# A change to a kernel

A Trainium2 kernel in raw Bass. Each change is traced through the code before it is run; then its result is given, and at the end why.

## The inputs

From the reference program:

~~~python
D_MODEL = 1024
BATCH = 1
SEQ = 256
DEPTH = 2
N_A_LAYERS = DEPTH // 2
N_B_LAYERS = DEPTH - N_A_LAYERS
PLE_DIM = 256
D_FF = 2816
EPS = 1e-6
N_SUBNORMS = 8
MLSTM_HEADS = 4
MLSTM_DV = D_MODEL // MLSTM_HEADS
MLSTM_DK = MLSTM_DV // 2
MLSTM_CHUNK = 128
MLSTM_QK_W = MLSTM_HEADS * MLSTM_DK
MLSTM_IN = 2 * MLSTM_QK_W + 2 * D_MODEL + 2 * MLSTM_HEADS
DIFF_HEAD_DIM = 64
DIFF_HEADS = D_MODEL // (2 * DIFF_HEAD_DIM)
Q_BLOCK = 128
DEPTH_2 = 1
N_HEADS = 16
HEAD_DIM = 64
ATTN_WIDTH = N_HEADS * HEAD_DIM
MOBA_BLOCK = 256
MOBA_TOPK = 3
MOBA_QBLOCK = 32
SSD_EXPAND = 2
SSD_INNER = SSD_EXPAND * D_MODEL
SSD_HEAD_DIM = 64
SSD_HEADS = SSD_INNER // SSD_HEAD_DIM
SSD_GROUPS = 8
SSD_STATE = 128
SSD_CONV = 4
SSD_CHUNK = 256
SSD_GN = SSD_GROUPS * SSD_STATE
SSD_CONV_CH = SSD_INNER + 2 * SSD_GN
PEER_HEADS = 8
PEER_NKEYS = 128
PEER_EXPERTS = PEER_NKEYS * PEER_NKEYS
PEER_QDIM = 256
PEER_TOPK = 16
PEER_TBLOCK = 128
N_BRANCH = 2
DEPTH_3 = 1
CHUNK = 64
D_RNN = 1280
def setup_inputs(seed=0):
    out = dict(first_inputs(seed))
    for name, value in second_inputs(seed + 1).items():
        if name != "x":
            out[name + "_2"] = value
    for name, value in third_inputs(seed + 2).items():
        if name != "x":
            out[name + "_3"] = value
    return out
def setup_inputs(seed=0):
    import zlib
    import numpy as np
    out = dict(_drawn_inputs(seed))
    spreads = {}
    factors = {'norm1_g_2': 6.719,
     'q_norm_g_2': 8.0,
     'k_norm_g_2': 8.0,
     'conv_b_2': 7.612,
     'd_skip_2': 28.792,
     'ssd_norm_g_2': 8.0,
     'norm2_g_2': 8.0,
     'w_peer_q_2': 3.027,
     'peer_keys1_2': 3.084,
     'peer_keys2_2': 3.102,
     'peer_u_2': 3.336,
     'peer_v_2': 3.048,
     'mix_norm_post_3': 16.594,
     'conv_a_b_3': 4.171,
     'b_rg_a_3': 64.0,
     'b_rg_x_3': 64.0,
     'b_merge_3': 64.0,
     'ffn_norm_post_3': 17.246,
     'conv_f_b_3': 26.649,
     'mix_norm_pre_3': 3.971,
     'ffn_norm_pre_3': 3.968}
    for name, (base, spread) in spreads.items():
        noise = np.random.default_rng([zlib.crc32(name.encode()), seed]).standard_normal(out[name].shape)
        drawn = base * np.exp(spread * noise) if base else spread * noise
        out[name] = jnp.asarray(drawn.astype(out[name].dtype))
    for name, factor in factors.items():
        out[name] = (out[name] * factor).astype(out[name].dtype)
    return out
~~~

## The kernel

This version passes the check below. Parts that the changes do not touch are left out, as marked.

~~~python
import math
from functools import partial
from contextlib import ExitStack
import numpy as np
import concourse.bass as bass
from concourse import mybir
F32 = mybir.dt.float32
F32R = mybir.dt.float32r
BF16 = mybir.dt.bfloat16
U32 = mybir.dt.uint32
ALU = mybir.AluOpType
ACT = mybir.ActivationFunctionType
AX = mybir.AxisListType
# ... lines 14 to 28 left out
COL = {}
# ... lines 30 to 46 left out
class Queues:
    def __init__(self):
        self.q = {e: [] for e in "TVSGD"}
        self.last = {e: None for e in "TVSGD"}
# ... lines 51 to 67 left out
        self.last[eng] = tok
# ... lines 69 to 85 left out
    def number(self):
        asked = set()
        for e in "TVSGD":
            for _, waits, _ in self.q[e]:
# ... lines 90 to 98 left out
def program(nc, d, out, mem, specs, ctx):
    known = len(specs)
    P = Queues()
    (raw, halves, AR, part_at, XH, XL, XF, cols, ident, identb, iota, mask, st, xsel, ps, spill) = mem
# ... lines 103 to 106 left out
    def T(fn, *w):
        return P.op("T", fn, w)
    def V(fn, *w, link=True):
        return P.op("V", fn, w, link)
    def S(fn, *w, link=True):
        return P.op("S", fn, w, link)
    def G(fn, *w, link=True):
        return P.op("G", fn, w, link)
    def dma(sem, o, i, *w, eng="D"):
        if sem not in counts:
            counts[sem] = 0
            names.append(sem)
# ... lines 119 to 123 left out
    vt = Later()
    vt.memset = later(nc.vector.memset)
    vt.tensor_copy = later(nc.vector.tensor_copy)
    vt.tensor_scalar = later(nc.vector.tensor_scalar)
    vt.tensor_single_scalar = later(nc.vector.tensor_single_scalar)
    vt.tensor_tensor = later(nc.vector.tensor_tensor)
    vt.scalar_tensor_tensor = later(nc.vector.scalar_tensor_tensor)
    vt.tensor_tensor_scan = later(nc.vector.tensor_tensor_scan)
    vt.tensor_reduce = later(nc.vector.tensor_reduce)
    vt.reciprocal = later(nc.vector.reciprocal)
    vt.bn_stats = later(nc.vector.bn_stats)
    vt.bn_aggr = later(nc.vector.bn_aggr)
    vt.max = later(nc.vector.max)
    vt.max_index = later(nc.vector.max_index)
    vt.match_replace = later(nc.vector.match_replace)
    sc = Later()
    sc.activation = later(nc.scalar.activation)
    gp = Later()
    gp.tensor_tensor = later(nc.gpsimd.tensor_tensor)
    gp.tensor_scalar = later(nc.gpsimd.tensor_scalar)
    mm = later(nc.tensor.matmul)
    transpose = later(nc.tensor.transpose)
    def ar(off, *shape):
        n = int(np.prod(shape))
        v = AR[:, off:off + n]
        if len(shape) == 2:
            v = v.rearrange("p (a b) -> p a b", b=shape[1])
        if len(shape) == 3:
            v = v.rearrange("p (a b c) -> p a b c", b=shape[1], c=shape[2])
        if len(shape) == 4:
            v = v.rearrange("p (a b c d) -> p a b c d", b=shape[1], c=shape[2], d=shape[3])
        return v
    def pair(off, n, lo=None):
        return tuple(part_at(o, n * 256)[:, :].rearrange("p (a b) -> p a b", b=256)
                     for o in (off, off + n * 256 if lo is None else lo))
    def col(name, i=0, w=1, p=None):
        o, _, pp = COL[name]
        return cols[0:(p or pp), o + i:o + i + w]
    def bc(ap, shape):
        return ap.broadcast_to(shape)
# ... lines 164 to 168 left out
    bg = [None, 0]
    def make_piece():
# ... lines 171 to 179 left out
        p, off, stride, a, b_ = pieces[i]
        src = raw[0:p, r, off:off + (a - 1) * stride + b_] if stride == b_ else \
            raw[0:p, r, 0:a * stride].rearrange("p (a b) -> p a b", b=stride)[:, :, off:off + b_]
        if stride == b_:
            src = src.rearrange("p (a b) -> p a b", b=b_)
        n = len(made) % NPIECE
        hi, lo = (halves[0:p, n, q, 0:a * b_].rearrange("p (a b) -> p a b", b=b_) for q in range(2))
        th = S(lambda: sc.activation(hi, src, ACT.Copy), raw_tok[r], piece_free[n], link=False)
        tl = V(lambda: vt.tensor_tensor(lo, src, hi.bitcast(F32), ALU.subtract), th, piece_free[n],
# ... lines 189 to 193 left out
    def chunk(dmas, pieces):
        if not known:
            order.extend((len(specs), i) for i in range(len(pieces)))
            specs.append((dmas, pieces))
        used[0] += len(pieces)
    def take():
        i = used[1]
        used[1] += 1
        while len(made) <= min(i + AHEAD, len(order) - 1):
            make_piece()
        for _ in range(bg[1]):
            if bg[0] is not None:
                bg[0] = advance(bg[0])
# ... lines 207 to 209 left out
    def advance(gen):
        for _ in gen:
            return gen
        return None
    def finish_bg():
        while bg[0] is not None:
            bg[0] = advance(bg[0])
    def split(hi, lo, src, *w):
        t = S(lambda: sc.activation(hi, src, ACT.Copy), w, link=False)
        return V(lambda: vt.tensor_tensor(lo, src, hi.bitcast(F32), ALU.subtract), t)
    bank_free = [None] * 8
    bank_n = [0]
    def bank():
        b = bank_n[0] % 8
        bank_n[0] += 1
        return b, bank_free[b]
    def free(b, *tok):
        bank_free[b] = list(tok)
    tc = dma("const", cols[:], d["cpack"])
    tc = dma("const", ident[:], d["kpack"][:, 0:128])
    tc = dma("const", iota[:], d["kpack"][:, 128:256])
    mst = ar(0, 256)
    tc = dma("const", mst, d["kpack"][:, 256:512])
    tx = dma("xin", x, d["x"].rearrange("b (j p) n -> p (b j) n", p=128))
    half = st[:, 0:16]
    V(lambda: vt.memset(half, -0.5))
# ... lines 236 to 239 left out
    X = (XH, XL)
    XN = ar(30720, 2, 1024)
# ... lines 242 to 251 left out
    def rstd(dst, ss, n, inv, *w):
        t = V(lambda: vt.tensor_scalar(ss, ss, inv, 1e-6, ALU.mult, ALU.add), *w)
# ... lines 254 to 258 left out
    def to_T(src, ncol, evac, *w):
        both = []
        for c in range(0, ncol, 2):
            b, fr = bank()
            t = None
            for cc in range(2):
                for j in range(2):
                    t = T(lambda: transpose(
                        ps[:, b, cc * 256 + j * 128:cc * 256 + j * 128 + 128],
                        src[:, j, (c + cc) * 128:(c + cc + 1) * 128], ident[:]), fr, w)
            e = drain(evac, [(c + cc, ps[:, b, cc * 256:cc * 256 + 256]) for cc in range(2)], t)
            free(b, e)
            both = (both + [e])[-2:]
        return both
    sums = [None]
    def square(j, h):
        i = 16 + 2 * j + h
        return lambda: sc.activation(XN[:, j, h * 512:(h + 1) * 512],
                                     x[:, j, h * 512:(h + 1) * 512], ACT.Square,
                                     accum_out=st[:, i:i + 1])
    def norm_x(*w):
        ts = sums[0]
        if ts is None:
            for j in range(2):
                for h in range(2):
                    ts = S(square(j, h), w, link=False)
# ... lines 285 to 291 left out
    def gain_T(dst, g, *w, src=None, n=8):
        hi, lo = dst
        src = XN if src is None else src
        toks = []
        for c in range(0, n, 2):
            b, fr = bank()
            for cc in range(2):
                for j in range(2):
                    t = T(lambda: transpose(
                        ps[:, b, cc * 256 + j * 128:cc * 256 + j * 128 + 128],
                        src[:, j, (c + cc) * 128:(c + cc + 1) * 128], ident[:]), fr, w)
            if g is None:
                ap = ps[:, b, :].rearrange("p (c t) -> p c t", t=256)
                ts = S(lambda: sc.activation(hi[:, c:c + 2, :], ap, ACT.Copy), t, link=False)
                tv = V(lambda: vt.tensor_tensor(lo[:, c:c + 2, :], ap,
                                                hi[:, c:c + 2, :].bitcast(F32), ALU.subtract), ts)
                toks += [tv, tv]
            else:
                for cc in range(2):
                    ap = ps[:, b, cc * 256:cc * 256 + 256]
                    ts = S(lambda: sc.activation(hi[:, c + cc, :], ap, ACT.Copy, scale=g(c + cc)),
                           t, link=False)
                for cc in range(2):
                    ap = ps[:, b, cc * 256:cc * 256 + 256]
                    tv = V(lambda: vt.scalar_tensor_tensor(
                        lo[:, c + cc, :], ap, g(c + cc), hi[:, c + cc, :].bitcast(F32),
                        ALU.mult, ALU.subtract), ts, link=False)
                    toks.append(tv)
            free(b, tv)
        return ByTile(toks)
    def tile_mms(out_, wp, acts, k0, a, first, last, waits, M=128):
        hi, lo, th, tl = wp
        xh, xl = acts
        fr, ta = waits
# ... lines 326 to 333 left out
    def projB(w, c0, nf, act, evac, ta, M=128, KT=8, p=128):
        F = 3 if M == 80 else 2
        for f in range(nf):
            if KT == 8 and f % F == 0:
                n = min(F, nf - f)
                chunk([(0, (8, n * M), w[:, c0 + f * M:c0 + (f + n) * M]
                        .rearrange("(k p) n -> p k n", p=128))],
                      [(128, g * M, n * M, 8, M) for g in range(n)])
            if KT == 16:
                chunk([(0, (16, M), w[:, c0 + f * M:c0 + (f + 1) * M]
                        .rearrange("(k p) n -> p k n", p=p))],
                      [(p, q * 8 * M, M, 8, M) for q in range(2)])
            if f % 2 == 0:
                b, fr = bank()
            o = f % 2 * 256
            for q in range(KT // 8):
                i, wp = take()
                t = tile_mms(ps[0:M, b, o:o + 256], wp, act, q * 8, 8, q == 0, q == KT // 8 - 1,
                             [fr, ta], M)
                give(i, t)
            if f % 2 == 1:
                free(b, evac(f - 1, 2, ps[0:M, b, :].rearrange("p (a t) -> p a t", t=256), t))
    def rows_mm(bs, wp, acts, k0, a, n, first, last, waits):
        hi, lo, th, tl = wp
# ... lines 358 to 372 left out
    def projA(w, c0, ncol, act, evac, ta, KT=8):
        for s0 in range(0, ncol, 512):
            bs = [bank() for _ in range(2)]
            for k0 in range(0, KT, 2):
                if k0 % 4 == 0:
                    n = min(4, KT - k0)
                    chunk([(0, (n, 512), w[k0 * 128:(k0 + n) * 128, c0 + s0:c0 + s0 + 512]
                            .rearrange("(k p) n -> p k n", p=128))],
                          [(128, q * 1024, 512, 2, 512) for q in range(n // 2)])
                i, wp = take()
                t = rows_mm(bs, wp, act, k0, 2, 512, k0 == 0, k0 == KT - 2, ta)
                give(i, t)
            for j in range(2):
                free(bs[j][0], evac(s0, j, ps[:, bs[j][0], :], t))
    def down(w, KT, act, ta, before=None, after=None):
# ... lines 388 to 404 left out
        i, (hi, lo, th, tl) = take()
        b, fr = bank()
# ... lines 407 to 412 left out
    def add_norm(src, name, factor, t, bs=None, more=True):
        gb, gv, tg = rows(name)
        ts = None
# ... lines 416 to 425 left out
        tr = V(lambda: vt.tensor_scalar(st[:, 24:26], st[:, 24:26], 1e-6, None, ALU.add))
        tr = G(lambda: gp.tensor_tensor(st[:, 26:28], st[:, 24:26], half[:, 0:2], ALU.pow), tr)
# ... lines 428 to 485 left out
        ta = gain_T(X, lambda c: col("ng", (l * 4 + 2 * i) * 8 + c), tn)
# ... lines 487 to 521 left out
    def mlstm(tx):
        tn = norm_x(tx)
        ta = gain_T(X, lambda c: col("ng", 8 + c), tn)
        w = d["mlstm_w_in"][0]
        qT, kT, oT = ar(0, 4, 256), ar(1024, 4, 256), ar(2048, 8, 256)
# ... lines 527 to 534 left out
        cc = ar(18432, 64)
# ... lines 536 to 566 left out
        tv = te[0]
        b, fr = bank()
# ... lines 569 to 578 left out
        for h in range(4):
# ... lines 580 to 585 left out
            S(lambda: sc.activation(wT[:, h, 0:256], ps[:, b, 0:256], ACT.Exp,
                                             bias=cc[:, h:h + 1]), t)
            t = S(lambda: sc.activation(wT[:, h, 256:384], ps[:, b, 256:384], ACT.Exp,
                                                 bias=cc[:, 4 + h:5 + h]))
# ... lines 590 to 604 left out
        for h in range(4):
            for j in range(2):
# ... lines 607 to 622 left out
                ts = S(lambda: sc.activation(
                    XN[:, j, h * 256:(h + 1) * 256], ym[:, j, h * 256:(h + 1) * 256], ACT.Square,
                    accum_out=cc[:, 40 + n:41 + n]), t)
        tr = rstd(cc[:, 48:56], cc[:, 40:48], 8, 1.0 / 256, ts)
# ... lines 627 to 631 left out
        def ev(c, ap, t):
            m = tmp[:, c % 4, :]
            t = V(lambda: vt.scalar_tensor_tensor(m, ap, col("hn", c), oT[:, c, :],
                                                  ALU.mult, ALU.mult), t, to)
            te[0] = split(ymT[0][:, c, :], ymT[1][:, c, :], m, t)
            return t
# ... lines 638 to 640 left out
    def ple(l, tx):
        tn = norm_x(tx)
        ta = gain_T(X, lambda c: col("ng", (l * 4 + 3) * 8 + c), tn)
# ... lines 644 to 648 left out
        def ev_e(c, j, ap, t):
            return S(lambda: sc.activation(eb[:, j, c:c + 512], ap, ACT.Copy), t, tn)
        gt = ar(4096, 2, 512)
        def ev_g(c, j, ap, t):
            t = S(lambda: sc.activation(gt[:, j, :], ap, ACT.Sigmoid), t, te[0])
            te[0] = V(lambda: vt.tensor_tensor(eb[:, j, c:c + 512], eb[:, j, c:c + 512],
                                               gt[:, j, :], ALU.mult), t)
            return t
        projA(d["w_ple_proj"][l], 0, 1024, pT, ev_e, [ta, tp], KT=2)
        projA(d["w_ple_gate"][l], 0, 1024, X, ev_g, ta)
        return add_norm(lambda j, h: eb[:, j, h * 512:(h + 1) * 512], f"g{l}7", 1.0, te[0])
    kS, vS = ar(20480, 8, 256), ar(22528, 2, 1024)
    def shared_kv(tn):
        kx = pair(16384, 8)
        ta = gain_T(kx, lambda c: col("kv", c), tn)
        def ev_k(f, n, ap, t):
            return S(lambda: sc.activation(kS[:, f:f + n, :], ap, ACT.Copy), t, link=False)
        def ev_v(c, j, ap, t):
            return S(lambda: sc.activation(vS[:, j, c:c + 512], ap, ACT.Copy), t)
        projB(d["w_kv"], 0, 8, kx, ev_k, ta)
        projA(d["w_kv"], 1024, 1024, kx, ev_v, ta)
# ... lines 670 to 685 stand in the diff
            tt = T(lambda: transpose(ps[:, b, i * 128:(i + 1) * 128],
                                                        D[:, i * 128:(i + 1) * 128], ident[:]),
                   fr, t)
        tt = V(lambda: vt.tensor_copy(dT, ps[:, b, 0:384]), tt, twar)
        free(b, tt)
        return tt
    def diff(tx):
        lam_init = 0.8 - 0.6 * math.exp(-0.3)
        tn = norm_x(tx)
        ta = gain_T(X, lambda c: col("ng", 5 * 8 + c), tn)
        qT = ar(0, 8, 256)
        o_ = ar(2048, 2, 1024)
        oT = pair(4096, 8)
        E = ar(8192, 2, 4, 384)
        dT = ar(11264, 2, 384)
        lam = ar(12288, 4, 64)
        sm = ar(12544, 64)
        tl = dma("lam", ar(12288, 256), d["rpack"][ROWS.index("misc"), 0:256].partition_broadcast(128),
                 tn, eng="G")
        V(lambda: vt.tensor_tensor(lam[:, 0:3:2, :], lam[:, 0:3:2, :], lam[:, 1:4:2, :], ALU.mult), tl)
        t = V(lambda: vt.tensor_reduce(sm[:, 0:2], lam[:, 0:3:2, :], AX.X, ALU.add))
# ... lines 707 to 763 stand in the diff
            t = V(lambda: vt.tensor_tensor(
                o_[:, j, :].rearrange("p (h v) -> p h v", v=128),
                o_[:, j, :].rearrange("p (h v) -> p h v", v=128),
                bc(sm[:, 32 + 8 * j:40 + 8 * j].unsqueeze(2), [128, 8, 128]), ALU.mult))
# ... lines 768 to 805 stand in the diff
        w = d["w_in_2"][0]
        C = 1024
        qt, kt = ar(0, 2, 1024), ar(2048, 2, 1024)
        vv = ar(4096, 2, 1024)
        qT, kT = ar(6144, 8, 256), ar(8192, 8, 256)
        dist = ar(10240, 384)
        sm = ar(10624, 128)
        Sb, E_, dT = ar(10752, 2, 384), ar(11520, 2, 384), ar(12288, 2, 384)
        yT = pair(13312, 8)
        tdist = dma("dist", dist, d["kpack"][:, 512:896], tn, eng="G")
# ... lines 816 to 818 left out
            return f
        def ev_v(c, j, ap, t):
            return S(lambda: sc.activation(vv[:, j, c:c + 512], ap, ACT.Copy), t)
        projA(w, 0, C, X, ev_qk(qt), ta)
        projA(w, C, C, X, ev_qk(kt), ta)
        tqk = P.last["V"]
# ... lines 825 to 857 stand in the diff
            s = Sb[:, h % 2, :]
            t = V(lambda: vt.scalar_tensor_tensor(s, dist, -slope, ps[:, b, 0:384],
                                                  ALU.mult, ALU.add), t, tdist, wS[h % 2])
            free(b, t)
            def rel(ts):
# ... lines 863 to 881 stand in the diff
        tmpc = ar(15360, 4, 256)
        rw = [AR[0:32, 23552 + 256 * i:23808 + 256 * i] for i in range(6)]
        dt, e_, r0, r1, ones, ac = rw
        cc = ar(25088, 256)
        L_ = ar(12288, 8, 384)
        cbs = ar(25344, 2, 384)
        b, t = small(w, 9216, 1, 32, X, ta)
        t = V(lambda: vt.tensor_scalar(dt, ps[0:32, b, 0:256], col("dtb"), None, ALU.add), t)
# ... lines 890 to 892 left out
        V(lambda: vt.scalar_tensor_tensor(dt, dt, 0.0, e_, ALU.max, ALU.add))
        t = S(lambda: sc.activation(cc[0:32, 255:256], col("al"), ACT.Exp))
        V(lambda: vt.tensor_scalar(cc[0:32, 255:256], cc[0:32, 255:256], -1.0, None, ALU.mult), t)
        V(lambda: vt.tensor_scalar(e_, dt, cc[0:32, 255:256], None, ALU.mult))
        V(lambda: vt.memset(ones, 1.0))
        t_row = V(lambda: vt.tensor_tensor_scan(ac, ones, e_, 0.0, ALU.mult, ALU.add))
        b, fr = bank()
        for i, r in enumerate((dt, ac)):
# ... lines 901 to 904 left out
        V(lambda: vt.tensor_copy(cc[:, 0:64], ps[:, b, 0:64]), t)
# ... lines 906 to 912 left out
        def conv(f, ap, t):
            m = tmpc[:, f % 4, :]
            t0 = S(lambda: sc.activation(m, ap, ACT.Identity, scale=col("cw", 3 * 32 + f),
                                         bias=col("cb", f)), t, tconv[f % 4])
            for s_ in (1, 2, 3):
                t1 = V(lambda: vt.scalar_tensor_tensor(
                    m[:, s_:256], ap[:, 0:256 - s_], col("cw", (3 - s_) * 32 + f), m[:, s_:256],
                    ALU.mult, ALU.add), t0)
            if f >= 16:
                dst = (BT if f < 24 else CT)[:, f % 8, :]
                tb[0] = S(lambda: sc.activation(dst, m, ACT.Silu), t1)
            else:
                pend.append((f, m, S(lambda: sc.activation(m, m, ACT.Silu), t1)))
            while pend and (len(pend) > 2 or f >= 16):
# ... lines 927 to 930 left out
        def xs_tile(f, m, t2):
# ... lines 932 to 935 left out
                       fr, t2)
            tb[1] = S(lambda: sc.activation(
                xs[:, :, f * 128:(f + 1) * 128],
                ps[:, b, 0:256].rearrange("p (j c) -> p j c", c=128), ACT.Copy), t3)
            free(b, tb[1])
            tconv[f % 4] = t3
# ... lines 942 to 949 stand in the diff
                xs[:, j, :].rearrange("p (h e) -> p h e", e=64),
                bc(cc[:, j * 32:j * 32 + 32].unsqueeze(2), [128, 32, 64]), ALU.mult), tb[1])
        gbi, gv, tg = rows("misc")
        for j in range(2):
            txs = V(lambda: vt.tensor_tensor(
                xs[:, j, :].rearrange("p (h e) -> p h e", e=64),
# ... lines 956 to 963 stand in the diff
            T(lambda: mm(ps[:, b, 0:256], BT[:, g, 0:128], CT[:, g, :],
                                  start=True, stop=True), fr, tb[0])
            t = T(lambda: mm(ps[:, b, 256:384], BT[:, g, 128:256], CT[:, g, 128:256],
                                      start=True, stop=True))
            cb = cbs[:, g % 2, :]
            tcb = V(lambda: vt.tensor_copy(cb, ps[:, b, 0:384]), t)
            free(b, tcb)
            toks = []
            for r in range(4):
                h = g * 4 + r
                b, fr = bank()
                sel = bc(ident[0:32, h:h + 1], [32, 128])
                T(lambda: mm(ps[:, b, 0:256], sel, ac, start=True, stop=False), fr, t_row)
                T(lambda: mm(ps[:, b, 0:256], identb[:], mkq2, start=False, stop=True))
                T(lambda: mm(ps[:, b, 256:384], sel, ac[:, 128:256],
                                          start=True, stop=False))
                t = T(lambda: mm(ps[:, b, 256:384], identb[:], mkq, start=False, stop=True))
                L = L_[:, h % 8, :]
                S(lambda: sc.activation(L[:, 0:256], ps[:, b, 0:256], ACT.Exp,
                                                      bias=cc[:, 64 + h:65 + h]), t, tcc, war_L[h % 8])
                t = S(lambda: sc.activation(L[:, 256:384], ps[:, b, 256:384], ACT.Exp,
                                                          bias=cc[:, 96 + h:97 + h]))
                free(b, t)
                toks.append((h, L, V(lambda: vt.tensor_tensor(L, L, cb, ALU.mult), t, tcb)))
            return toks
        todo = decays(0)
        for g in range(8):
# ... lines 991 to 994 left out
            for h, L, t in toks:
                o = (h % 4) * 64
                hs = slice(h * 64, h * 64 + 64)
# ... lines 998 to 1010 left out
            for j in range(2):
                ts = S(lambda: sc.activation(
                    XN[:, j, 0:256], xs[:, j, gs], ACT.Square,
                    accum_out=cc[:, 128 + j * 8 + g:129 + j * 8 + g]), t)
        tr = rstd(cc[:, 144:160], cc[:, 128:144], 16, 1.0 / 256, ts)
# ... lines 1016 to 1027 left out
        tt = ar(2048, 2, 2, 256)
        mx = pair(4096, 8)
# ... lines 1030 to 1045 left out
    def peer(tx):
        tn = norm_x(tx)
        ta = gain_T(X, lambda c: col("n2", c), tn)
# ... lines 1049 to 1051 left out
        qT = ar(B0, 16, 256)
# ... lines 1053 to 1060 left out
        tq = P.last["S"]
# ... lines 1062 to 1074 left out
        ts = t
# ... lines 1076 to 1207 left out
        before = None
# ... lines 1209 to 1246 left out
        tr = [None]
# ... lines 1248 to 1261 left out
    def mix3(tx):
        tn = norm_x(tx)
        ta = gain_T(X, lambda c: col("mp", c), tn)
# ... lines 1265 to 1284 left out
        def conv(f, ap, t):
            m = xc[0:80, f, :]
            t0 = S(lambda: sc.activation(m, ap, ACT.Identity, scale=col("aw", 3 * 16 + f),
                                         bias=col("ab", f)), t)
# ... lines 1289 to 1293 left out
        projB(w, 0, 16, X, ev_xa, ta, M=80)
# ... lines 1295 to 1298 left out
        projB(w, 1280, 16, X, ev_ga, ta, M=80)
# ... lines 1300 to 1312 left out
        qT, kT, vv = ar(17536, 8, 256), ar(19584, 8, 256), ar(21632, 2, 1024)
        def ev_q(f, n, ap, t):
# ... lines 1315 to 1322 left out
        tya = [None]
        def lru():
# ... lines 1325 to 1338 left out
            for f in range(0, 16, 4):
# ... lines 1340 to 1342 left out
                yield
                V(lambda: vt.scalar_tensor_tensor(z, z, 1.0, T_, ALU.add, ALU.mult))
                yield
                t2 = V(lambda: vt.tensor_scalar(z, z, -1.0, None, ALU.mult))
                t2 = S(lambda: sc.activation(z, z, ACT.Sqrt), t2)
                yield
                V(lambda: vt.tensor_tensor(i_, i_, z, ALU.mult), t2)
                yield
            for f in range(16):
                V(lambda: vt.tensor_tensor_scan(xc[0:80, f], rr[0:80, f], ii[0:80, f], 0.0,
                                                ALU.mult, ALU.add))
                yield
            for f in range(0, 16, 4):
                t2 = V(lambda: vt.tensor_tensor(fl(ya[:, f:f + 4]), fl(ya[:, f:f + 4]),
                                                fl(xc[:, f:f + 4]), ALU.mult), tga)
                yield
                tya[0] = split(fl(yh[:, f:f + 4]), fl(yl[:, f:f + 4]), fl(ya[:, f:f + 4]), t2)
                yield
        bg[:] = [lru(), 4]
        projB(w, 2560, 8, X, ev_q, ta)
        projB(w, 3584, 8, X, ev_k, ta)
        projA(w, 4608, 1024, X, ev_v, ta)
        tqkv = P.last["S"]
# ... lines 1366 to 1372 stand in the diff
        E_, dT = ar(23680, 2, 384), ar(24448, 2, 384)
        ones = AR[0:16, 25216:25472]
        b, t = small(w, 5632, 1, 16, X, ta)
        t = V(lambda: vt.tensor_scalar(cum, ps[0:16, b, 0:256], col("fo"), None, ALU.add), t, tya)
        free(b, t)
        log_sigmoid(cum, e_, r0, r1, t)
        V(lambda: vt.memset(ones, 1.0))
        V(lambda: vt.tensor_tensor_scan(r0, ones, cum, 0.0, ALU.mult, ALU.add))
        trow = V(lambda: vt.tensor_scalar(ncum, r0, -1.0, None, ALU.mult))
        cumr = r0
        def score(h):
            p0 = 64 * (h % 2)
            b, fr = bank()
            sl = ident[0:16, h:h + 1]
            def part(o, n, q0):
                T(lambda: mm(ps[:, b, o:o + n], qT[p0:p0 + 64, h // 2, q0:q0 + 128],
                             kT[p0:p0 + 64, h // 2, 0:n], start=True, stop=False), fr, tqkv)
                T(lambda: mm(ps[:, b, o:o + n], bc(sl, [16, 128]), ncum[:, 0:n],
                             start=False, stop=False), trow)
                T(lambda: mm(ps[:, b, o:o + n], cumr[:, q0:q0 + 128], bc(sl, [16, n]),
                             start=False, stop=False))
                return T(lambda: mm(ps[:, b, o:o + n], identb[:], mqk2 if n == 256 else mqk,
                                    start=False, stop=True))
            part(0, 128, 0)
# ... lines 1397 to 1429 stand in the diff
    def ffn3(tx):
        tn = norm_x(tx)
        ta = gain_T(X, lambda c: col("fp", c), tn)
        hT = pair(0, 24)
        u = ar(12288, 2, 4, 256)
        hb = ar(14336, 2, 2, 256)
        war = {}
        def taps(f, banks, t):
            m = u[:, f // 2 % 2]
            items = [(m[:, a * 2 + q, :], ps[:, b, q * 256:q * 256 + 256], a * 24 + f + q)
                     for a, b in enumerate(banks) for q in range(2)]
            for v, ap, c in items:
                t0 = S(lambda: sc.activation(v, ap, ACT.Identity, scale=col("fw", 2 * 48 + c),
                                             bias=col("fb", c)), t, war.get(f - 4), link=False)
            last = [t0] * 4
            for s_ in (1, 2):
                for q, (v, ap, c) in enumerate(items):
                    last[q] = V(lambda: vt.scalar_tensor_tensor(
                        v[:, s_:256], ap[:, 0:256 - s_], col("fw", (2 - s_) * 48 + c), v[:, s_:256],
                        ALU.mult, ALU.add), last[q], link=False)
            free(banks[0], last[3])
            free(banks[1], last[3])
            return last[3]
# ... lines 1453 to 1480 left out
    def _(eng):
        P.emit("D", eng, sems)
        eng.wait_ge(sems["out"], 16)
    @block.tensor
    def _(eng):
        P.emit("T", eng, sems)
    @block.vector
    def _(eng):
        P.emit("V", eng, sems)
    @block.scalar
    def _(eng):
        P.emit("S", eng, sems)
    @block.gpsimd
    def _(eng):
        P.emit("G", eng, sems)
# ... lines 1496 to 1516 left out
            ctx.enter_context(nc.psum_tensor("ps", [128, 8, 512], F32)),
# ... lines 1518 to 1546 left out
        "qn": np.tile(z["q_norm_g_2"].T, (2, 1)), "kn": np.tile(z["k_norm_g_2"].T, (2, 1)),
# ... lines 1548 to 1584 left out
~~~

## The check

Each version is built for the chip and then run in the instruction-level simulator with its race detector on. The run must end, and the outputs must be finite and agree with the reference within bounds. A version can fail by a data race, a semaphore race, a deadlock, NaN or inf, wrong values, a read of memory that it has not written, or a refusal by the build. The simulator fills memory that was never written with NaN and refuses most reads of bytes that still belong to an earlier tile.

## Change 1, to the kernel above

~~~diff
--- before.py
+++ after.py
@@ -670,16 +670,21 @@
     def softmax(src, E, so, t, twar):
         for j in range(2):
             V(lambda: vt.tensor_reduce(st[:, so + 2 + j:so + 3 + j], src(j), AX.X, ALU.max,
-                                           negate=True), t, link=False)
+                                       negate=True), t, link=False)
         tm = P.last["V"]
         for j in range(2):
             o = E[:, 0:128] if j == 0 else E[:, 128:384]
             ts = S(lambda: sc.activation(o, src(j), ACT.Exp,
-                                                  bias=st[:, so + 2 + j:so + 3 + j],
-                                                  accum_out=st[:, so + 4 + j:so + 5 + j]),
+                                         bias=st[:, so + 2 + j:so + 3 + j],
+                                         accum_out=st[:, so + 4 + j:so + 5 + j]),
                    tm, twar, link=False)
-        tr = V(lambda: vt.reciprocal(st[:, so:so + 2], st[:, so + 4:so + 6]), ts)
-        return ts, tr
+        return ts
+    def heads(n, stages):
+        for i in range(n + len(stages) - 1):
+            for k, stage in enumerate(stages):
+                if 0 <= i - k < n:
+                    stage(i - k)
+                    yield
     def transpose_P(D, dT, t, twar):
         b, fr = bank()
         for i in range(3):
@@ -707,57 +712,72 @@
         t = S(lambda: sc.activation(sm[:, 2:4], sm[:, 0:2], ACT.Exp), t)
         V(lambda: vt.tensor_tensor(sm[:, 4:5], sm[:, 3:4], sm[:, 2:3], ALU.subtract), t)
         V(lambda: vt.tensor_scalar(sm[:, 4:5], sm[:, 4:5], -lam_init, None, ALU.add))
+        tq = [None] * 8
         def ev_q(f, n, ap, t):
-            return S(lambda: sc.activation(qT[:, f:f + n, :], ap, ACT.Copy, scale=0.125), t,
-                     link=False)
-        projB(d["diff_w_q"][0], 0, 8, X, ev_q, ta)
-        tq = P.last["S"]
-        war_E, war_D = [None, None], [None, None]
-        for h in range(8):
-            so = 32 + 12 * (h % 2)
-            Es = []
+            tq[f] = tq[f + 1] = S(lambda: sc.activation(qT[:, f:f + n, :], ap, ACT.Copy,
+                                                        scale=0.125), t, link=False)
+            return tq[f]
+        war_E, ready = {}, {}
+        war_D, tsq = {}, [None]
+        def scores(h):
+            assert tq[h] or not known
+            so = 32 + 12 * (h % 3)
             for c in range(2):
                 b, fr = bank()
                 p0 = 64 * c
                 T(lambda: mm(ps[:, b, 0:128], qT[p0:p0 + 64, h, 0:128],
-                                             kS[p0:p0 + 64, h, 0:128], start=True, stop=False),
-                  fr, tq)
+                             kS[p0:p0 + 64, h, 0:128], start=True, stop=False), fr, tq[h])
                 T(lambda: mm(ps[:, b, 0:128], identb[:], mqk, start=False, stop=True))
                 T(lambda: mm(ps[:, b, 128:384], qT[p0:p0 + 64, h, 128:256],
-                                             kS[p0:p0 + 64, h, :], start=True, stop=False))
+                             kS[p0:p0 + 64, h, :], start=True, stop=False))
                 t = T(lambda: mm(ps[:, b, 128:384], identb[:], mqk2, start=False, stop=True))
-                e = E[:, h % 2, c, :]
-                ts, tr = softmax(lambda j, b=b: ps[:, b, 0:128] if j == 0 else ps[:, b, 128:384],
-                                 e, so + 6 * c, t, war_E[h % 2])
+                ts = softmax(lambda j, b=b: ps[:, b, 0:128] if j == 0 else ps[:, b, 128:384],
+                             E[:, h % 2, c, :], so + 6 * c, t, war_E.get(h - 2))
                 free(b, ts)
-                Es.append(e)
+            ready[h] = ts
+        def turn(h):
+            so = 32 + 12 * (h % 3)
+            V(lambda: vt.reciprocal(st[:, so:so + 2], st[:, so + 4:so + 6]), ready[h])
+            V(lambda: vt.reciprocal(st[:, so + 6:so + 8], st[:, so + 10:so + 12]))
             V(lambda: vt.tensor_scalar(st[:, so + 6:so + 8], st[:, so + 6:so + 8],
-                                             sm[:, 4:5], None, ALU.mult))
-            D = E[:, h % 2, 2, :]
-            for j in range(2):
-                o = slice(0, 128) if j == 0 else slice(128, 384)
-                V(lambda j=j, o=o, a=Es[1], so=so: vt.tensor_scalar(
-                    a[:, o], a[:, o], st[:, so + 6 + j:so + 7 + j], None, ALU.mult))
-                t = V(lambda j=j, o=o, a=Es[0], b_=Es[1], so=so, D=D: vt.scalar_tensor_tensor(
-                    D[:, o], a[:, o], st[:, so + j:so + 1 + j], b_[:, o], ALU.mult, ALU.add))
-            war_E[h % 2] = t
-            td = transpose_P(D, dT[:, h % 2, :], t, war_D[h % 2])
+                                       sm[:, 4:5], None, ALU.mult))
+            a0, a1, D = (E[:, h % 2, c, :] for c in range(3))
+            os_ = (slice(0, 128), slice(128, 384))
+            t = [V(lambda: vt.tensor_scalar(a1[:, o], a1[:, o], st[:, so + 6 + j:so + 7 + j],
+                                            None, ALU.mult), P.last["V"], link=False)
+                 for j, o in enumerate(os_)]
+            for j, o in enumerate(os_):
+                t[j] = V(lambda: vt.scalar_tensor_tensor(
+                    D[:, o], a0[:, o], st[:, so + j:so + 1 + j], a1[:, o], ALU.mult, ALU.add),
+                    t[j], link=False)
+            war_E[h] = t[1]
+            ready[h] = transpose_P(D, dT[:, h % 2, :], t, war_D.get(h - 2))
+        def values(h):
             b, fr = bank()
-            T(lambda: mm(ps[:, b, 0:128], dT[:, h % 2, 0:128],
-                                  vS[:, 0, h * 128:(h + 1) * 128], start=True, stop=True), fr, td)
-            T(lambda: mm(ps[:, b, 128:256], dT[:, h % 2, 128:256],
-                                  vS[:, 0, h * 128:(h + 1) * 128], start=True, stop=False))
-            t = T(lambda: mm(ps[:, b, 128:256], dT[:, h % 2, 256:384],
-                                      vS[:, 1, h * 128:(h + 1) * 128], start=False, stop=True))
-            war_D[h % 2] = t
+            hs = slice(h * 128, (h + 1) * 128)
+            T(lambda: mm(ps[:, b, 0:128], dT[:, h % 2, 0:128], vS[:, 0, hs],
+                         start=True, stop=True), fr, ready[h])
+            T(lambda: mm(ps[:, b, 128:256], dT[:, h % 2, 128:256], vS[:, 0, hs],
+                         start=True, stop=False))
+            t = T(lambda: mm(ps[:, b, 128:256], dT[:, h % 2, 256:384], vS[:, 1, hs],
+                             start=False, stop=True))
+            war_D[h] = t
             t = V(lambda: vt.tensor_copy(
-                o_[:, :, h * 128:(h + 1) * 128],
-                ps[:, b, 0:256].rearrange("p (j v) -> p j v", v=128)), t)
+                o_[:, :, hs], ps[:, b, 0:256].rearrange("p (j v) -> p j v", v=128)), t)
             free(b, t)
             for j in range(2):
-                ts = S(lambda: sc.activation(
-                    XN[:, j, 0:128], o_[:, j, h * 128:(h + 1) * 128], ACT.Square,
+                tsq[0] = S(lambda: sc.activation(
+                    XN[:, j, 0:128], o_[:, j, hs], ACT.Square,
                     accum_out=sm[:, 8 + j * 8 + h:9 + j * 8 + h]), t)
+        def attention():
+            for _ in range(9):
+                yield
+            yield from heads(8, (scores, turn, values))
+        bg[:] = [attention(), 3]
+        projB(d["diff_w_q"][0], 0, 8, X, ev_q, ta)
+        finish_bg()
+        bg[1] = 0
+        ts = tsq[0]
         tr = rstd(sm[:, 32:48], sm[:, 8:24], 16, 1.0 / 128, ts)
         tr = V(lambda: vt.tensor_scalar(sm[:, 32:48], sm[:, 32:48], 1.0 - lam_init, None, ALU.mult), tr)
         for j in range(2):
@@ -768,38 +788,36 @@
         e = gain_T(oT, lambda c: col("sub"), t, src=o_)
         bs, t = down(d["diff_w_out"][0], 8, oT, e)
         return add_norm(bank_src(bs), "g13", 1.0, t, bs)
-    def attn(score, vv, yt, yT, E_, dT, tv):
-        war_E, war_D = [None, None], [None, None]
-        ready = {}
-        def begin(h):
+    def attn(score, vv, yt, E_, dT, tv):
+        war_E, war_D, ready = {}, {}, {}
+        def scores(h):
             src, t, release = score(h)
-            ts, tr = softmax(src, E_[:, h % 2, :], 32 + 12 * (h % 2), t, war_E[h % 2])
-            release(ts)
-            ready[h] = ts, tr
-        begin(0)
-        for h in range(16):
-            so = 32 + 12 * (h % 2)
-            e = E_[:, h % 2, :]
-            if h < 15:
-                begin(h + 1)
-            ts, tr = ready[h]
-            td = transpose_P(e, dT[:, h % 2, :], ts, war_D[h % 2])
-            war_E[h % 2] = P.last["T"]
+            ready[h] = softmax(src, E_[:, h % 2, :], 32 + 12 * (h % 3), t, war_E.get(h - 2))
+            release(ready[h])
+        def turn(h):
+            ready[h] = [transpose_P(E_[:, h % 2, :], dT[:, h % 2, :], ready[h],
+                                    war_D.get(h - 2)), ready[h]]
+            war_E[h] = P.last["T"]
+        def values(h):
+            so = 32 + 12 * (h % 3)
+            td, ts = ready[h]
             b, fr = bank()
             hs = slice(h * 64, h * 64 + 64)
             T(lambda: mm(ps[:, b, 0:64], dT[:, h % 2, 0:128], vv[:, 0, hs],
-                                         start=True, stop=True), fr, td, tv)
+                         start=True, stop=True), fr, td, tv)
             T(lambda: mm(ps[:, b, 64:128], dT[:, h % 2, 128:256], vv[:, 0, hs],
-                                         start=True, stop=False))
+                         start=True, stop=False))
             t = T(lambda: mm(ps[:, b, 64:128], dT[:, h % 2, 256:384], vv[:, 1, hs],
-                                             start=False, stop=True))
-            war_D[h % 2] = t
+                             start=False, stop=True))
+            war_D[h] = t
+            V(lambda: vt.reciprocal(st[:, so:so + 2], st[:, so + 4:so + 6]), ts)
+            tr = P.last["V"]
             for j in range(2):
                 t = V(lambda: vt.tensor_scalar(
                     yt[:, j, hs], ps[:, b, j * 64:j * 64 + 64], st[:, so + j:so + j + 1], None,
-                    ALU.mult), t, tr)
+                    ALU.mult), t, tr, link=False)
             free(b, t)
-        return gain_T(yT, None, t, src=yt)
+        return heads(16, (scores, turn, values))
     def mix2(tx):
         tn = norm_x(tx)
         ta = gain_T(X, lambda c: col("n1", c), tn)
@@ -825,33 +843,44 @@
         projA(w, 2 * C, C, X, ev_v, ta)
         tvv = P.last["S"]
         sq = XN
-        for i, z in enumerate((qt, kt)):
-            for j in range(2):
-                t = S(lambda: sc.activation(sq[:, j, :], z[:, j, :], ACT.Square), tqk, P.last["V"])
-                t = V(lambda: vt.tensor_reduce(
-                    sm[:, i * 32 + j * 16:i * 32 + j * 16 + 16],
-                    sq[:, j, :].rearrange("p (h e) -> p h e", e=64), AX.X, ALU.add), t)
-        V(lambda: vt.tensor_scalar(sm[:, 0:64], sm[:, 0:64], 1.0 / 64, 1e-6, ALU.mult, ALU.add))
-        V(lambda: vt.memset(XN[:, 0, 0:64], -0.5))
-        tr = G(lambda: gp.tensor_tensor(sm[:, 64:128], sm[:, 0:64], XN[:, 0, 0:64], ALU.pow), P.last["V"])
-        tr = V(lambda: vt.tensor_scalar(sm[:, 64:96], sm[:, 64:96], 0.125, None, ALU.mult), tr)
-        for i, z in enumerate((qt, kt)):
-            for j in range(2):
-                t = V(lambda: vt.tensor_tensor(
-                    z[:, j, :].rearrange("p (h e) -> p h e", e=64),
-                    z[:, j, :].rearrange("p (h e) -> p h e", e=64),
-                    bc(sm[:, 64 + i * 32 + j * 16:80 + i * 32 + j * 16].unsqueeze(2), [128, 16, 64]),
-                    ALU.mult), tr)
-            def ev(c, ap, t, i=i):
-                return V(lambda: vt.tensor_scalar((qT, kT)[i][:, c, :], ap, col(("qn", "kn")[i]),
-                                                  None, ALU.mult), t)
-            e = to_T(z, 8, ev, t)
-        tqT = e
+        tqT = [None]
+        def qk_norm():
+            ts = tqk
+            for i, z in enumerate((qt, kt)):
+                for j in range(2):
+                    t = S(lambda: sc.activation(sq[:, j, :], z[:, j, :], ACT.Square), ts,
+                          P.last["V"])
+                    t = V(lambda: vt.tensor_reduce(
+                        sm[:, i * 32 + j * 16:i * 32 + j * 16 + 16],
+                        sq[:, j, :].rearrange("p (h e) -> p h e", e=64), AX.X, ALU.add), t)
+                    yield
+            V(lambda: vt.tensor_scalar(sm[:, 0:64], sm[:, 0:64], 1.0 / 64, 1e-6, ALU.mult,
+                                       ALU.add))
+            V(lambda: vt.memset(XN[:, 0, 0:64], -0.5))
+            tr = G(lambda: gp.tensor_tensor(sm[:, 64:128], sm[:, 0:64], XN[:, 0, 0:64], ALU.pow),
+                   P.last["V"])
+            yield
+            tr = V(lambda: vt.tensor_scalar(sm[:, 64:96], sm[:, 64:96], 0.125, None, ALU.mult), tr)
+            for i, z in enumerate((qt, kt)):
+                for j in range(2):
+                    t = V(lambda: vt.tensor_tensor(
+                        z[:, j, :].rearrange("p (h e) -> p h e", e=64),
+                        z[:, j, :].rearrange("p (h e) -> p h e", e=64),
+                        bc(sm[:, 64 + i * 32 + j * 16:80 + i * 32 + j * 16].unsqueeze(2),
+                           [128, 16, 64]), ALU.mult), tr)
+                    yield
+                def ev(c, ap, t, i=i):
+                    return V(lambda: vt.tensor_scalar((qT, kT)[i][:, c, :], ap,
+                                                      col(("qn", "kn")[i]), None, ALU.mult), t)
+                for c in range(0, 8, 2):
+                    tqT[0] = to_T(z[:, :, c * 128:(c + 2) * 128], 2,
+                                  lambda cc, ap, t: ev(c + cc, ap, t), t)
+                    yield
         def score(h):
             p0 = 64 * (h % 2)
             b, fr = bank()
             T(lambda: mm(ps[:, b, 0:128], qT[p0:p0 + 64, h // 2, 0:128],
-                         kT[p0:p0 + 64, h // 2, 0:128], start=True, stop=True), fr, tqT)
+                         kT[p0:p0 + 64, h // 2, 0:128], start=True, stop=True), fr, tqT[0])
             t = T(lambda: mm(ps[:, b, 128:384], qT[p0:p0 + 64, h // 2, 128:256],
                              kT[p0:p0 + 64, h // 2, :], start=True, stop=True))
             slope = 2.0 ** (-8.0 * (h + 1) / 16)
@@ -863,19 +892,29 @@
                 wS[h % 2] = ts
             return (lambda j: s[:, 0:128] if j == 0 else s[:, 128:384]), t, rel
         wS = [None, None]
-        tyT = attn(score, vv, qt, yT, E_, dT, [tvv, tqT])
+        def attention():
+            yield from qk_norm()
+            yield from attn(score, vv, qt, E_, dT, tvv)
+        zz = ar(19456, 2, 2048)
+        def ev_z(c, j, ap, t):
+            return S(lambda: sc.activation(zz[:, j, c:c + 512], ap, ACT.Silu), t, link=False)
         mixT = ar(17408, 8, 256)
-        gA = ar(0, 8, 256)
+        gA = ar(23552, 8, 256)
         def ev_ga(f, n, ap, t):
-            return S(lambda: sc.activation(gA[:, f:f + n, :], ap, ACT.Sigmoid), t, tyT, link=False)
+            return S(lambda: sc.activation(gA[:, f:f + n, :], ap, ACT.Sigmoid), t, link=False)
+        bg[:] = [attention(), 3]
+        projA(w, 3072, 2048, X, ev_z, ta)
+        tz = P.last["S"]
         projB(w, 9248, 8, X, ev_ga, ta)
         tga = P.last["S"]
+        finish_bg()
+        bg[1] = 0
+        tyT = gain_T(yT, None, P.last["V"], src=qt)
         def ev_ya(f, n, ap, t):
             return V(lambda: vt.tensor_tensor(mixT[:, f:f + n, :], ap, gA[:, f:f + n, :], ALU.mult),
                      t, tga, link=False)
         projB(d["w_attn_o_2"][0], 0, 8, yT, ev_ya, tyT)
         tma = P.last["V"]
-        zz = ar(19456, 2, 2048)
         BT, CT = ar(0, 8, 256), ar(2048, 8, 256)
         xs = ar(4096, 2, 2048)
         xd = ar(8192, 2, 2048)
@@ -942,8 +981,6 @@
         tb = [None, None]
         pend = []
         projB(w, 5120, 32, X, ev_conv, [ta, tma])
-        def ev_z(c, j, ap, t):
-            return S(lambda: sc.activation(zz[:, j, c:c + 512], ap, ACT.Silu), t)
         for j in range(2):
             txd = V(lambda: vt.tensor_tensor(
                 xd[:, j, :].rearrange("p (h e) -> p h e", e=64),
@@ -956,8 +993,6 @@
                 xs[:, j, :].rearrange("p (h e) -> p h e", e=64),
                 bc(gv[:, 256:288].unsqueeze(2), [128, 32, 64]), ALU.mult), tg)
         gbfree[gbi] = txs
-        projA(w, 3072, 2048, X, ev_z, ta)
-        tz = P.last["S"]
         war_L = [None] * 8
         def decays(g):
             b, fr = bank()
@@ -1366,7 +1401,7 @@
         finish_bg()
         bg[1] = 0
         tya = tya[0]
-        yt, yT = ar(0, 2, 1024), pair(2048, 8, lo=12288)
+        yt, yT = ar(0, 2, 1024), pair(17536, 8)
         rw = [AR[0:16, 16384 + 256 * i:16640 + 256 * i] for i in range(4)]
         cum, e_, r0, r1 = rw
         ncum = r1
@@ -1397,33 +1432,35 @@
             t = part(128, 256, 128)
             return (lambda j: ps[:, b, 0:128] if j == 0 else ps[:, b, 128:384]), t, \
                 lambda ts: free(b, ts)
-        tyT = attn(score, vv, yt, yT, E_, dT, tqkv)
         mg = ar(14336, 8, 256)
-        gt = ar(17536, 8, 256)
-        tt = ar(23680, 2, 2, 256)
-        mx = pair(19584, 8)
+        gt = (ar(2048, 8, 256), ar(12288, 8, 256))
+        tt = ar(21632, 2, 2, 256)
+        mx = pair(0, 8)
         tg = [None]
         def ev_g(i):
             def f(c, n, ap, t):
-                w_ = P.last["V"]
                 for q in range(n):
-                    tg[0] = S(lambda: sc.activation(gt[:, c + q, :], ap[:, q, :], ACT.Sigmoid,
-                                                    bias=col("bm", 8 * i + c + q)), t, tyT, w_,
+                    tg[0] = S(lambda: sc.activation(gt[i][:, c + q, :], ap[:, q, :], ACT.Sigmoid,
+                                                    bias=col("bm", 8 * i + c + q)), t, tya,
                               link=False)
                 return tg[0]
             return f
         def ev_pa(f, n, ap, t):
-            return V(lambda: vt.tensor_tensor(mg[:, f:f + n, :], ap, gt[:, f:f + n, :], ALU.mult),
-                     t, tg[0], link=False)
+            return V(lambda: vt.tensor_tensor(mg[:, f:f + n, :], ap, gt[0][:, f:f + n, :],
+                                            ALU.mult), t, tg[0], link=False)
         def ev_pb(f, n, ap, t):
             m = tt[:, f // 2 % 2]
-            k = V(lambda: vt.tensor_tensor(m, ap, gt[:, f:f + n, :], ALU.mult), t, tg[0])
+            k = V(lambda: vt.tensor_tensor(m, ap, gt[1][:, f:f + n, :], ALU.mult), t, tg[0])
             t = V(lambda: vt.tensor_tensor(m, mg[:, f:f + n, :], m, ALU.add))
             split(mx[0][:, f:f + n, :], mx[1][:, f:f + n, :], m, t)
             return k
+        bg[:] = [attn(score, vv, yt, E_, dT, tqkv), 2]
         projB(w, 5648, 8, X, ev_g(0), ta)
         projB(d["w_proj_a_3"][0], 0, 8, (yh[0:80], yl[0:80]), ev_pa, tya, KT=16, p=80)
         projB(w, 6672, 8, X, ev_g(1), ta)
+        finish_bg()
+        bg[1] = 0
+        tyT = gain_T(yT, None, P.last["V"], src=yt)
         projB(d["w_proj_b_3"][0], 0, 8, yT, ev_pb, tyT)
         bs, t = down(d["w_out_3"][0], 8, mx, P.last["V"])
         return add_norm(bank_src(bs), "mpost", 1.0, t, bs)
~~~

### Trace

1. Hunks in order.
   - `softmax` loses its reciprocal and returns `ts`. `heads` is new: a generator that yields after each stage.
   - `diff`: attention is split into `scores`, `turn` and `values`, with `so` taken mod 3 in `st` and E, dT taken mod 2. It runs through `bg[:] = [attention(), 3]` inside the q `projB`.
   - `attn` becomes three stages. The reciprocal moves to `values`.
   - `mix2`: `qk_norm` becomes a generator with a per-two-column `to_T`. gA moves to 23552, and zz (19456) is computed early. Background rate 3 covers `projA(w, 3072, 2048, ...)` and `projB(w, 9248, ...)`.
   - `mix2`: the late `ev_z`/`projA` are removed.
   - `mix3`: yT moves to 17536, gt becomes 2048 and 12288, tt moves to 21632, mx moves to 0. Background rate 2 covers three `projB` calls.

2. Stage order. `heads(8, ...)` gives i=0: scores(0); i=1: scores(1), turn(0); i=2: scores(2), turn(1), values(0); i=7: scores(7), turn(6), values(5); i=9: values(7). Are E and dT, two slots each, enough? scores(2) writes E slot 0 and waits for `war_E.get(0)`, which turn(0) set at i=1. turn(2) writes dT slot 0 and waits for `war_D.get(0)`, which values(0) set at i=2, before turn(2) at i=3. Both closed.

3. Is `st` safe with three slots? In `attn`, `so` is 32, 44 or 56. scores(3) reuses slot 0 at i=3, after values(0) at i=2 has read it. The new V reduce writes `so+2`, `so+3` and follows the values(0) reads on V; the S `accum_out` waits for `tm`, which is later on V. In `diff`, turn(0) reads the sums even earlier. The highest column is 56+11=67. The width of `st` is left out, so it is not judged.

4. Does scores(h) in `diff` have its q? Nine empty yields use up takes f=0, 1 and 2. Take f=3 runs scores(0), scores(1), turn(0); `tq[0]` and `tq[1]` were set at f=1. Take f=4 runs scores(2), with tq[2] set at f=3. Take f=6 runs scores(4), with tq[4] set at f=5. Take f=7 runs scores(5), also set at f=5. `finish_bg` runs scores(6) after f=7. Closed; the assert holds.

5. Which PSUM banks does the interleaving touch? `bank()` is `b = bank_n[0] % 8`, then `bank_n[0] += 1`, returning `bank_free[b]`. It keeps no record that a bank is still in use by a caller that has not yet reached `free`. Before this change the visible background work, `lru`, took no bank; now every stage does.

6. `diff`, f=4. `projB` calls `bank()` and gets b. `take()` then advances three stages: scores(2) takes b+1, b+2; turn(1) takes b+3 through `transpose_P`; values(0) takes b+4. The f=4 matmuls fill `ps[0:M, b, 0:256]`. At f=5 no new bank is asked for. `take()` runs scores(3) on b+5, b+6; turn(2) on b+7; values(1) on b+8, which is b again. `free(b, evac(...))` comes only after the f=5 matmuls, so values(1) waits only for the stale free token of the bank's previous user.

7. The consequence on the T queue is: f=4 matmuls into bank b columns 0:256; values(1) with `start=True` into bank b columns 0:256; then f=5 matmuls into columns 256:512 of bank b. The first projection is overwritten before the S evacuation reads it, so qT for head 4 holds attention output. Meanwhile V's `tensor_copy` of values(1) reads bank b. It waits for the values matmul, but the f=5 matmuls wait only for `[fr, ta]` and their weight pieces, never for that copy. The Trainium skill's PSUM page says a TensorE write and a VectorE read in the same bank and quadrant collide, even at disjoint columns.

8. Is it worse in `mix2`? `projA` takes `bs = [bank() for _ in range(2)]`, say b and b+1, and calls `take()` at k0=0, 2, 4, 6 before freeing either. At rate 3 that is 12 stages. In steady attention each head's score, turn and values take one bank each, so 12 banks: b+2 to b+7, then b, b+1, and onwards. A score that lands in b writes 0:384 and V reads `ps[:, b, 0:384]`. The following `rows_mm` writes all 512 columns of b for its next k0, with waits that do not name that V read. This is the same bytes, read by V and written by T, with no order between them. It also destroys the running accumulation of zz.

9. Could unseen lines close this? `bank` and `free` are printed whole, as are the loops of `projA`, `projB` and the background loop of `take`. `tile_mms` and `rows_mm` receive only the waits named in their calls. Nothing printed reserves a bank. In `mix3`, rate 2 gives at most four stages, four banks, between a KT=8 bank and its free. The KT=16 call has four takes per bank, so eight stages: eight one-bank stages reach the held bank again while heads are still left.

10. Are the `mix3` buffers sound? yT at 17536..21632 covers qT and kT, written after `finish_bg`, with transposes following the score matmuls. mx 0..4096 covers yt and gt[0]; `ev_pb` writes it after matmuls that waited for `tyT`, and gt[0] was read by earlier V work. tt covers vv, written after the value matmuls. gt waits for `tya`. These close. In `mix2`, gA at 23552..25600 is read by `ev_ya` before the later `rw` writes, the first of which is a V op with `link` left True and so waits for V's previous instruction, so that closes too.

11. Is there a deadlock? Every wait names a token issued earlier in the one program pass, the stale bank tokens included, so no cycle appears.

12. Weighing. The wrap onto a held bank happens on every build, first in `diff` at f=5 and then widely in `mix2`. It corrupts values too, but a T write and a V read of the same bank that nothing orders are reported by the race detector while the run is in progress, before outputs are compared. The forecast is a data race on a PSUM bank, with wrong values as the second choice.

Verdict before the run: it fails with a data race (chance of passing: 4 in 100).

### Result

The version failed with a data race.

~~~text
PsumBankConflict: PSUM bank conflict (core 0): DVE READ(ps) and the earlier PE WRITE(ps) both use PSUM bank 7, partitions 0-31, and nothing orders them: the earlier instruction is PE instruction #5346 and engine DVE is only synchronized with PE instructions through #5327.
Prior Instruction I-6907 :  PE Matmult out=[dt.float32@ps_set+3840:[[4096, 128], [1, 256]]] in=[dt.float32r@XH_set+512:[[2048, 128], [1, 256]], dt.float32r@halves_set+5376:[[8192, 128], [1, 128]]] start_tensor_calc=False stop_tensor_calc=False tile_size=(128, 128) tile_position=(0, 0) 
Current Instruction I-24108 : DVE TensorCopy wait:S[done_V]>=593 out=[dt.float32@AR_set+2176:[[32768, 128], [1024, 2], [1, 128]]] in=[dt.float32@ps_set+3584:[[4096, 128], [1, 256]]]  update:S[done_V]++1
~~~

## Trying a fix

Steps 5 and 6 found it. The DVE TensorCopy out of `ps_set+3584` into `AR_set+2176` is `values(1)` reading bank 7. PE instruction #5346 at `ps_set+3840` is the odd-`f` half of the q `projB`, which still holds that bank; DVE is ordered only through #5327.

~~~diff
--- before.py
+++ after.py
@@ -220,5 +220,8 @@
     bank_free = [None] * 8
     bank_n = [0]
+    open_banks = set()
     def bank():
+        while bank_n[0] % 8 in open_banks:
+            bank_n[0] += 1
         b = bank_n[0] % 8
         bank_n[0] += 1
@@ -226,4 +229,5 @@
     def free(b, *tok):
         bank_free[b] = list(tok)
+        open_banks.discard(b)
     tc = dma("const", cols[:], d["cpack"])
     tc = dma("const", ident[:], d["kpack"][:, 0:128])
@@ -346,4 +350,5 @@
             if f % 2 == 0:
                 b, fr = bank()
+                open_banks.add(b)
             o = f % 2 * 256
             for q in range(KT // 8):
@@ -374,4 +379,5 @@
         for s0 in range(0, ncol, 512):
             bs = [bank() for _ in range(2)]
+            open_banks.update(b for b, _ in bs)
             for k0 in range(0, KT, 2):
                 if k0 % 4 == 0:
~~~

Background stages now skip the one bank held by `projB` or the two held by `projA` until `free`, leaving at least six. Each background stage frees its own banks before it yields, so no other holder needs a mark. Waits still name earlier tokens, so no deadlock appears. The printed buffers and slots close; the remaining risk is a hidden second fault, chiefly the early `zz` and the moved buffers against left-out lines. Chance of passing: 85 in 100.

The patched version passed the check.

The run confirms that marking the banks held by `projB` and `projA` removes the reported conflict and exposes no other failure; it was not run on a chip. The patch cures the fault. While a mark stands, other work rotates over six or seven banks instead of eight. Marking inside `bank()` and clearing in `free` is another place, if every caller reaches `free`; callers in the left-out lines would have to be checked. The `projA` hunk was not tested alone.

## Why change 1 failed

The rule that decides the case is the Trainium skill's PSUM page: a TensorE write and a VectorE read of one bank and quadrant must be ordered, even at disjoint columns. Before the change, attention ran outside the projections, and the printed lines of the background work `lru` take no bank, so no printed background stage took one between a projection's `bank()` and its `free`. A chip would be harmed: the page reports PSUM_COLLISION with wrong reads where the two accesses overlap in time, and the f=4 projection would be overwritten before its evacuation in any case (not run).

The trace in hindsight. The forecast was right. Step 6 decided it, with step 7 naming the same pair of accesses. Step 5 says "now every stage does" take a bank. The nine empty yields and the square and scaling stages of `qk_norm` take none, and `scores` in `diff` takes two. Step 6 says values(1) "waits only for the stale free token"; its first matmul also waits for `ready[h]`, which does not protect the bank. The second fault, the overwritten head 4 projection, and the wraps in `mix2` and `mix3` are closed in the patched version, since its marks cover both `projB` and `projA`. That pass also bears out steps 2 to 4, 10 and 11 for the simulator. Step 3 left the width of `st` open, and step 9 spoke of `tile_mms` and `rows_mm`, whose bodies are partly left out.

To carry over. When work that takes PSUM banks from a round-robin counter is interleaved into a loop that already holds a bank, count the banks taken between that loop's `bank()` and its `free`; in a rotation of eight, the eighth bank taken after a held one is the held one again, unless the counter skips it.
